# A change to a kernel

A Trainium2 kernel in raw Bass. Each change is traced through the code before it is run; then its result is given, and at the end why.

## The inputs

From the reference program:

~~~python
D_MODEL = 1024
BATCH = 1
SEQ = 256
DEPTH = 2
GRID_W = 64
CTX_LEN = 256
N_EVEN = (DEPTH + 1) // 2
N_ODD = DEPTH // 2
HEAD_DIM = 64
ATTN_HEADS = 8
KV_HEADS = 2
GQA_GROUP = ATTN_HEADS // KV_HEADS
WINDOW = 128
ATTN_BLOCK = 128
ROPE_BASE = 10000.0
GMLP_GROUPS = 8
GMLP_DIM = 64
CHUNK = 128
Q_W = ATTN_HEADS * HEAD_DIM
KV_W = KV_HEADS * HEAD_DIM
A_W = GMLP_GROUPS * GMLP_DIM
IN_W = Q_W + 2 * KV_W + 2 * A_W
MIX_W = Q_W + A_W
POOL_WINDOWS = (2, 4, 8, 16)
POOL_GROUPS = 4
POOL_DIM = D_MODEL // POOL_GROUPS
PEER_HEADS = 8
PEER_NKEYS = 128
PEER_EXPERTS = PEER_NKEYS * PEER_NKEYS
PEER_TOPK = 16
PEER_DKEY = 256
PEER_DHALF = PEER_DKEY // 2
PEER_BLOCK = 128
N_MOD = 6
EPS = 1e-6
N_HEADS = D_MODEL // HEAD_DIM
SB_HEADS = N_HEADS // 4
DIL_HEADS = N_HEADS - SB_HEADS
DIL_PATTERNS = ((128, 1), (512, 4), (2048, 16))
DIL_GROUP_HEADS = DIL_HEADS // len(DIL_PATTERNS)
OUT_WIDTH = (SB_HEADS + DIL_GROUP_HEADS) * HEAD_DIM
BLOCK = 128
N_BUCKETS = 32
D_FF = 2816
def setup_inputs(seed=0):
    out = dict(first_inputs(seed))
    for name, value in second_inputs(seed + 1).items():
        if name != "x":
            out[name + "_2"] = value
    return out
def setup_inputs(seed=0):
    import zlib
    import numpy as np
    out = dict(_drawn_inputs(seed))
    spreads = {}
    factors = {'norm1_g': 3.052,
     'attn_sink': 64.0,
     'gmlp_b_s': 4.895,
     'pool_scale': 5.198,
     'attn_q_norm_2': 8.0,
     'attn_k_norm_2': 8.0,
     'rw_w1_2': 8.0,
     'rw_w2_2': 8.0,
     'rw_a0_2': 2.88,
     'rw_a1_2': 3.211,
     'rw_a2_2': 3.201,
     'rw_kk_2': 28.752,
     'rw_lnx_b_2': 23.297,
     'rw_lnx_g_2': 2.943}
    for name, (base, spread) in spreads.items():
        noise = np.random.default_rng([zlib.crc32(name.encode()), seed]).standard_normal(out[name].shape)
        drawn = base * np.exp(spread * noise) if base else spread * noise
        out[name] = __import__('jax').numpy.asarray(drawn.astype(out[name].dtype))
    for name, factor in factors.items():
        out[name] = (out[name] * factor).astype(out[name].dtype)
    return out
~~~

## The kernel

This version passes the check below. Parts that the changes do not touch are left out, as marked.

~~~python
import contextlib
import numpy as np
import concourse.bass as bass
from concourse import mybir
F32 = mybir.dt.float32
U32 = mybir.dt.uint32
F32R = mybir.dt.float32r
ALU = mybir.AluOpType
ACT = mybir.ActivationFunctionType
AX = mybir.AxisListType.X
P = 128
SEQ = 256
NT = SEQ // P
D = 1024
KD = D // P
# ... lines 16 to 18 left out
HD = 64
# ... lines 20 to 23 left out
GROUPS = 8
# ... lines 25 to 30 left out
BLK = 256
# ... lines 32 to 36 left out
TRIANGLE = 3 * P
RH = 16
C = 32
CH = P // C
SLOTS = 6
# ... lines 42 to 55 left out
    same = (pi[:, None] // C) == (pi[None, :] // C)
    quarter = HD // 4
    inv = np.power(np.float32(10000.0), -np.arange(quarter, dtype=np.float32) / np.float32(quarter))
    row, col = (t // 64).astype(np.float32), (t % 64).astype(np.float32)
# ... lines 60 to 85 left out
    half = N_BUCKETS // 2
# ... lines 87 to 103 left out
        self.sem, self.n = nc.alloc_semaphore(name), 0
    def up(self, ins, by=1):
        ins.then_inc(self.sem, by)
        self.n += by
        return self.n
class Kit:
    def __init__(self, nc, dram):
        self.nc, self.dram, self.counts, self.taken = nc, dram, {}, 0
        self.bank = [nc.alloc_psum_tensor(f"bank{i}", [P, 512], F32) for i in range(8)]
        self.step = {e: Count(nc, f"{e}_step") for e in ("dve", "act", "pool")}
# ... lines 114 to 120 left out
    def dve(self, ins):
        self.nc.vector.wait_ge(self.step["dve"].sem, self.step["dve"].up(ins))
    def pool(self, ins):
        self.nc.gpsimd.wait_ge(self.step["pool"].sem, self.step["pool"].up(ins))
    def act(self, ins):
        self.nc.scalar.wait_ge(self.step["act"].sem, self.step["act"].up(ins))
    def roots(self, act, jobs):
        ready, made = self.count("variance_ready"), self.count("root_made")
        for i, (dst, src) in enumerate(jobs):
            act.wait_ge(ready.sem, made.n + 1)
            made.up(self.nc.scalar.activation(dst, src, ACT.Sqrt))
    def keep_clock(self, bank, times, cols=slice(0, 512)):
        for _ in range(times):
            self.nc.tensor.matmul(bank[:, cols], self.busy[:, 0:P], self.busy[:, cols], start=True, stop=True)
    def load(self, eng, dst, src, slow=False):
        self.count("loaded").up(eng.dma_start(dst, src, allow_slow_non_contiguous=slow), 16)
class Weights:
    def __init__(self, kit):
        nc = kit.nc
        self.ring = nc.alloc_sbuf_tensor("weight_ring", [P, SLOTS, 2048], F32)
# ... lines 141 to 167 left out
        self.kit, self.dram = kit, dram
# ... lines 169 to 179 left out
        self.at = {"multiply": 0, "add": 0, "fetch": 0, "accumulate": 0, "half": HALF_SLOTS}
        self.done = []
    def place(self, ring, half_ring, sums, lines, cwide):
        self.ring, self.half_ring, self.sums, self.lines, self.cwide = ring, half_ring, sums, lines, cwide
# ... lines 184 to 302 left out
def opening(kit, dram, rows, bias, xc, hcT, x_hi, x_lo, junk, sc, gains, first_halves):
# ... lines 304 to 307 left out
    copied, made = kit.count("first_part_copied"), kit.count("first_columns_sb_lowered")
# ... lines 309 to 316 left out
    with kit.sb("ss", [P, 3, 2 * NT]) as ss, kit.sb("first_rows", [P, 2, BLK]) as part, \
            kit.sb("columns", [P, 5 * KD]) as cols, kit.sb("c_silu", [P, 2, KD]) as cs, nc.Block() as block:
        tiles = [x[:, 0], x[:, 1], xc[:, 0], xc[:, 1]]
# ... lines 320 to 393 left out
        def _(dve):
# ... lines 395 to 422 left out
            dve.wait_ge(made.sem, 2)
# ... lines 424 to 446 left out
def first_block(kit, dram, rows, vec, bias, shared):
# ... lines 448 to 454 left out
    with contextlib.ExitStack() as stack:
# ... lines 456 to 469 left out
        heads = late[:, 0:NT * nqk * HD].rearrange("p (t n) -> p t n", t=NT)
# ... lines 471 to 485 left out
        bank = lambda b: kit.bank[b % 2][:, :].rearrange("p (t n) -> p t n", t=2)
# ... lines 487 to 491 left out
        with nc.Block() as block:
# ... lines 493 to 749 left out
            def _(dve):
# ... lines 751 to 831 left out
                def add_gated(j):
                    dve.wait_ge(W.multiplied, b0 + nb + j + 1)
                    cols = slice(j * BLK, (j + 1) * BLK)
# ... lines 835 to 919 left out
def experts(kit, dram, rows, vec, late_bias, shared):
# ... lines 921 to 938 left out
        for hh in range(first, PH):
# ... lines 940 to 973 left out
    sums = lambda j: [kit.bank[pair(j) + half] for half in range(2)]
    jobs = [(T, k) for T in range(NT) for k in (0, 4)]
    J = GROUP_HEADS
    with kit.sb("rows", [P, ROW_SLOTS, 2 * D]) as ring, kit.sb("keysT", [P, 2, P]) as keysT, \
# ... lines 978 to 988 left out
        top, ftop, fpart, row = halves(small[:, 0]), halves(small[:, 1]), pairs(small[:, 2]), pairs(small[:, 3])
# ... lines 990 to 994 left out
        wide = kit.hT[:].rearrange("p k n -> p (k n)")
# ... lines 996 to 1096 left out
        def _(pe):
# ... lines 1098 to 1127 left out
            def spread_row(n):
# ... lines 1129 to 1137 left out
                rowed.up(nc.tensor.matmul(kit.bank[3][:, :], kit.ones[here, 0:P], stage[here, :], start=True, stop=True,
                                          tile_position=(32 * (part + n % 2), 0)))
# ... lines 1140 to 1153 left out
            def pool(T):
                pe.wait_ge(normed.sem, n0 + (3 if T else 5))
                W.wait(pe, b_bands)
                parts = ((mixed, 1), (edge_normed, 0)) if T else ((h[:, 0], 0), (mixed, 1))
                for k in range(KD):
                    for i, (a, s) in enumerate(parts):
                        mm = nc.tensor.matmul(kit.bank[k // 4][:, k % 4 * P:(k % 4 + 1) * P], a[:, k * P:(k + 1) * P],
                                              bands[:, k // 2, s, T * P:(T + 1) * P], start=(i == 0), stop=(i == 1))
                    if k % 4 == 3:
                        pooled.up(mm)
# ... lines 1164 to 1268 left out
        def _(act):
# ... lines 1270 to 1325 left out
            for j, (L, hh, T, k, kind) in enumerate(slots):
# ... lines 1327 to 1443 left out
                if j in NEXT_HIGH_AT:
# ... lines 1445 to 1447 left out
                    nc.scalar.copy((w_high, x_high)[i], W.ring[:, (b_next + i) % SLOTS, :]).then_inc(high_made.sem, 1)
# ... lines 1449 to 1453 left out
        def _(dve):
            step = kit.step["dve"]
# ... lines 1456 to 1463 left out
            def route(g):
# ... lines 1465 to 1468 left out
                for T in tiles:
                    dve.wait_ge(copied.sem, c0 + q + 1)
                    top16s(kit, dve, [(top[:, T, s], itop[:, T, s], sc[:, T, s], spare[:, T, s], 0) for s in range(2)])
                    dve.wait_ge(step.sem, step.n)
# ... lines 1473 to 1475 left out
                for T in tiles:
                    made = step.up(nc.vector.tensor_tensor(
# ... lines 1478 to 1480 left out
                    dve.wait_ge(step.sem, step.n)
# ... lines 1482 to 1516 left out
            def finish(T, last, factor):
                dve.wait_ge(summed.sem, su0 + last + 1)
                for half, bank in enumerate(sums(last)):
                    cols = slice(half * 512, (half + 1) * 512)
                    made = nc.vector.tensor_tensor(out[:, cols], bank[:, :], factor[:, cols], ALU.mult)
# ... lines 1522 to 1530 left out
            def mix(T):
# ... lines 1532 to 1535 left out
                for i in range(2):
                    cols = slice(i * 512, (i + 1) * 512)
                    made = nc.vector.tensor_tensor(out[:, cols], kit.bank[2 + i][:, :], pool_scale[:, cols], ALU.mult)
# ... lines 1539 to 1555 left out
            for j, (L, hh, T, k, kind) in enumerate(slots):
# ... lines 1557 to 1629 left out
                if c == 6:
                    inverse(0, 5)
                    made = modulate(h[:, 0], 0, gain1, shift1)
# ... lines 1633 to 1697 left out
def top16s(kit, dve, jobs):
    nc = kit.nc
    step = kit.step["dve"]
    last = [n for _, _, _, _, n in jobs]
    for stage in range(5):
        for j, (values, indices, data, spare, _) in enumerate(jobs):
            if last[j]:
                dve.wait_ge(step.sem, last[j])
# ... lines 1706 to 1728 left out
        self.squares, self.root, self.factor, self.half = (factors[:, i] for i in range(4))
        self.wide, self.spread = wide, spread
    def block(self, kit, g):
        return kit.weights.ring[:, g % SLOTS, :], self.high[g % SPLIT_SLOTS], self.low[g % SPLIT_SLOTS]
class Turn:
    def __init__(self, kit, halves, gain, banks, pieces, behind=True):
        self.kit, self.halves, self.gain, self.banks, self.pieces, self.behind = kit, halves, gain, banks, pieces, behind
# ... lines 1736 to 1751 left out
        for T, k in self.pieces[i]:
# ... lines 1753 to 1766 left out
    def square(self, act, T, junk):
        if self.behind:
            act.wait_ge(self.added.sem, self.a0 + max(i for i, piece in enumerate(self.pieces) if any(t == T for t, _ in piece)) + 1)
        self.kit.act(self.kit.nc.scalar.activation(junk, self.kit.x[:, T], ACT.Square, accum_out=self.halves.squares[:, T:T + 1]))
    def root(self, act):
        self.kit.nc.scalar.activation(self.halves.root, self.halves.squares, ACT.Sqrt, scale=1.0 / D, bias=self.kit.eps) \
# ... lines 1773 to 1775 left out
        ins = self.kit.nc.vector.reciprocal(self.halves.factor, self.halves.root)
# ... lines 1777 to 1784 left out
class SplitBlocks:
    def __init__(self, kit, halves, nb):
        self.kit, self.halves, self.nb, self.b0 = kit, halves, nb, kit.weights.used
# ... lines 1788 to 1796 left out
    def make_high(self, act, b, reg=None):
# ... lines 1798 to 1801 left out
        self.kit.nc.scalar.copy(hi, w).then_inc(self.high_made.sem, 1)
# ... lines 1803 to 1806 left out
class FeedForward(SplitBlocks):
# ... lines 1808 to 1813 left out
        self.scaled, self.silued, self.ready, self.steps, self.placed, self.spread, self.done = (
            kit.count(n) for n in ("cat_written_gate_scaled", "silued", "cat_low_hidden_ready", "projected_hidden_steps", "factor_placed", "factor_spread",
                                   "mod_sum_added_quarter_summed"))
# ... lines 1817 to 1845 left out
    def up_products(self, pe, f, reg=None, late=None):
        nc, W, halves = self.kit.nc, self.kit.weights, self.halves
        for v in range(2):
            b = self.up_block(f, v)
            self.wait(pe, self.split.sem, self.p0 + b + 1, reg, 6)
            if f > 1 or f == 1 and not self.apart:
                self.wait(pe, self.steps.sem, self.m0 + 4 * (f - 1) + v + 1, reg, 8)
            elif f == 1 and self.spread_bank in (2 * v, 2 * v + 1):
                pe.wait_ge(self.steps.sem, self.m0 + 1)
            w_hi, w_lo = self.shaped(b, KD)
            order = [(s, k) for k in range(KD) for s in range(2)] if f == 0 else [(s, k) for s in range(2) for k in range(KD)]
            for s, k in order:
# ... lines 1858 to 1862 left out
                cols = slice(s * P, (s + 1) * P)
# ... lines 1864 to 1867 left out
    def down_product(self, pe, f, T, half, last=False):
# ... lines 1869 to 1878 left out
        for T in range(NT):
# ... lines 1880 to 1883 left out
        kit, nc = self.kit, self.kit.nc
        self.up_products(pe, 0, late=late)
        pe.wait_ge(self.placed.sem, self.pl0 + 1)
        for T in range(NT):
# ... lines 1888 to 1933 left out
        kit, nc, halves = self.kit, self.kit.nc, self.halves
        dve.wait_ge(self.turn.factored.sem, self.turn.f0 + 1)
        nc.vector.tensor_scalar(halves.half, halves.factor, 0.5, None, ALU.mult)
        for T in range(NT):
            ins = nc.vector.tensor_scalar(halves.spread[:, T, :], kit.ident, halves.factor[:, T:T + 1], None, ALU.mult)
        ins.then_inc(self.placed.sem, 1)
    def scale_gate(self, dve, f, reg=None):
# ... lines 1941 to 1947 left out
        self.wait(dve, self.steps.sem, self.m0 + 4 * f + 1, reg, 8)
        nc.vector.tensor_tensor(gate, gate, self.halves.wide.unsqueeze(1).to_broadcast([P, 2, SEQ]), ALU.mult) \
            .then_inc(self.scaled.sem, 1)
    def lift_low(self, act, f, v, reg=None):
        self.wait(act, self.kit.weights.multiplied, self.b0 + self.up_block(f, v) + 1, reg, 6)
        if v == 1 and f > 0:
            self.wait(act, self.steps.sem, self.m0 + 4 * (f - 1) + 3, reg, 8)
# ... lines 1955 to 1958 left out
    def join(self, dve, f, v, out, reg):
# ... lines 1960 to 1963 left out
        ins.then_inc(self.steps.sem, 1)
    def make_hidden(self, dve, f, reg=None):
# ... lines 1966 to 1969 left out
        self.wait(dve, self.steps.sem, self.m0 + 4 * f + 2, reg, 8)
        self.wait(dve, self.silued.sem, self.s0 + f + 1, reg, 2)
        nc.vector.tensor_tensor(self.gate[:, f % 2], self.gate[:, f % 2], self.lift[:], ALU.mult).then_inc(self.steps.sem, 1)
        self.wait(dve, self.steps.sem, self.m0 + 4 * f + 3, reg, 8)
        nc.vector.tensor_copy(flat(self.hid), self.gate[:, f % 2]).then_inc(self.steps.sem, 1)
        self.wait(dve, self.steps.sem, self.m0 + 4 * f + 4, reg, 8)
# ... lines 1976 to 1995 left out
        T, half = q % 2, q // 2
# ... lines 1997 to 2001 left out
        return self.kit.nc.vector.scalar_tensor_tensor(out=xs, in0=self.kit.bank[4 + 2 * T + half][:, :],
                                                       scalar=self.halves.half[:, T:T + 1], in1=xs, op0=ALU.mult, op1=ALU.add)
def halves_of(kit, stack, shared=()):
# ... lines 2005 to 2029 left out
        for T, k in [(T, k) for k in range(KD) for T in range(NT)] if b == 0 else [(T, k) for T in range(NT) for k in range(KD)]:
# ... lines 2031 to 2042 left out
        for T in range(NT):
# ... lines 2044 to 2048 left out
        for T in range(NT):
# ... lines 2050 to 2053 left out
class Attention:
# ... lines 2055 to 2060 left out
        self.kit, self.halves, self.project = kit, halves, project
# ... lines 2062 to 2065 left out
        self.steps, self.mask = sb("steps", [P, 3, P], F32R), sb("mask", [P, TRIANGLE], F32R)
        self.sq = sb("sq", [P, 8, HD])
        self.st, self.gmax, self.rows = sb("st", [P, 3, 8]), sb("gmax", [P, 8, DIL_GROUPS]), sb("rows", [P, 4, 8])
# ... lines 2069 to 2088 left out
        self.at = {}
# ... lines 2090 to 2098 left out
    def side(self, j):
        return slice(j % 2 * HD, (j % 2 + 1) * HD)
# ... lines 2101 to 2106 left out
    def issue(self, sp):
        kit = self.kit
        kit.load(sp, self.gains[:, 0:2], kit.dram["head_gains"])
        scratch = kit.dram["bias_scratch"]
# ... lines 2111 to 2139 left out
        for hh in range(SB_HEADS):
# ... lines 2141 to 2149 left out
        bank = self.kit.bank[hh % 2]
        after, ones, ident = (self.steps[:, i] for i in range(3))
# ... lines 2152 to 2165 left out
        bank = self.kit.bank[self.SCORE_BANKS[n % 4]]
# ... lines 2167 to 2170 left out
    def mix(self, pe, n):
# ... lines 2172 to 2175 left out
        for kt in range(NT):
            v_high, v_low = (v[:, kt, g, j // 2 * P:(j // 2 + 1) * P] for v in (self.v_high, self.v_low))
            queries, cols = slice(kt * P, SEQ), slice(kt * SEQ, (kt + 2) * P if kt == 0 else TRIANGLE)
# ... lines 2179 to 2182 left out
    def stick_mix(self, pe):
        for hh in range(SB_HEADS):
            pe.wait_ge(self.exped.sem, self.at["exped"] + 8 + hh + 1)
            out = self.kit.bank[1][self.side(hh), hh // 2 * SEQ:(hh // 2 + 1) * SEQ]
            for kt in range(NT):
                cols = slice(0, SEQ) if kt == 0 else slice(SEQ, TRIANGLE)
# ... lines 2189 to 2212 left out
        for hh in range(SB_HEADS):
# ... lines 2214 to 2216 left out
        for hh in range(SB_HEADS):
# ... lines 2218 to 2220 left out
        for hh in range(SB_HEADS):
# ... lines 2222 to 2233 left out
        for hh in range(SB_HEADS):
# ... lines 2235 to 2247 left out
    def prepare(self, dve, l0):
        nc, kit = self.kit.nc, self.kit
# ... lines 2250 to 2253 left out
        nc.vector.tensor_tensor(self.gains[:, 2:3], self.gains[:, 0:1], self.gains[:, 1:2], ALU.mult).then_inc(self.made.sem, 1)
    def squares(self, dve, i):
        nc, kit = self.kit.nc, self.kit
# ... lines 2257 to 2262 left out
        nc, kit = self.kit.nc, self.kit
# ... lines 2264 to 2282 left out
        nc, kit = self.kit.nc, self.kit
# ... lines 2284 to 2292 left out
        self.kit.nc.vector.scalar_tensor_tensor(out=lg, in0=z, scalar=0.0, in1=lg, op0=ALU.max, op1=ALU.add).then_inc(self.softened.sem, 1)
# ... lines 2294 to 2313 left out
def second_block_start(kit, dram, shared):
# ... lines 2315 to 2320 left out
    made = kit.count("columns_ready")
    m0 = made.n
    made.n += 1
    with contextlib.ExitStack() as stack:
# ... lines 2325 to 2328 left out
        row = work[:, 1024:2048]
# ... lines 2330 to 2342 left out
        with nc.Block() as block:
# ... lines 2344 to 2401 left out
            def _(act):
# ... lines 2403 to 2417 left out
                act.wait_ge(made.sem, m0 + 1)
# ... lines 2419 to 2432 left out
                for i in range(project.nb):
# ... lines 2434 to 2441 left out
                    if 1 <= i <= 8:
                        if i == 1:
                            act.wait_ge(attention.made.sem, attention.at["made"] + 1)
# ... lines 2445 to 2474 left out
            def _(dve):
# ... lines 2476 to 2491 left out
                nc.vector.tensor_tensor(gain[:], kit.gains[:, 0], kit.gains[:, 6], ALU.mult).then_inc(made.sem, 1)
                dve.wait_ge(made.sem, m0 + 1)
# ... lines 2494 to 2572 left out
    with sb("R", [P, NT, D]) as R:
        with sb("K", [P, NT, D]) as K, sb("V", [P, NT, D]) as V, sb("A", [P, NT, D]) as A, \
                sb("KK", [P, NT, D]) as KK, sb("G", [P, NT, D]) as G, sb("bonus", [P, NT, RH]) as bonus, \
# ... lines 2576 to 2583 left out
def project_mixes(kit, dram, R, K, V, A, KK, L, G, rs):
    nc, W = kit.nc, kit.weights
    x, h, hT = kit.x, kit.h, kit.hT
    b0, slots, nb, per = W.used, 2, 12, 4
# ... lines 2588 to 2601 left out
    made, squared, ready, rooted = (kit.count(n) for n in ("keys_raw", "keys_squared", "variance_ready", "root_made"))
    m0 = rooted.n
    with kit.sb("mix_high", [P, 2, KD, SEQ], F32R) as x_hi, kit.sb("mix_low", [P, 2, KD, SEQ], F32R) as x_lo, \
# ... lines 2605 to 2645 left out
        def _(act):
# ... lines 2647 to 2667 left out
            for b in range(1, nb + slots):
# ... lines 2669 to 2681 left out
                if b == nb - 1:
                    for T in range(NT):
                        act.wait_ge(made.sem, T + 1)
# ... lines 2685 to 2745 left out
def heads(a):
    return a.rearrange("p (h d) -> p h d", d=HD)
def wide(row, n=HD):
    return row.unsqueeze(2).to_broadcast([P, row.shape[1], n])
def wkv(kit, dram, R, K, V, A, KK, L, G, wide_in, rows, chunks, Kd, turned1, twa, tgb, st, bonus, PC):
    nc, W = kit.nc, kit.weights
    CT, NS, HALF = NT * CH, NT * RH, 8 * HD
    rate = float(np.exp(-0.5))
    chunk = lambda c: slice(c * C, (c + 1) * C)
    other = lambda c: chunk(c + 1 - c % 2 * 2)
    pair = lambda c: slice(c // 2 * 2 * C, c // 2 * 2 * C + 2 * C)
    side = lambda hh: slice(hh % 2 * HD, (hh % 2 + 1) * HD)
    cols = lambda hh: slice(hh * HD, (hh + 1) * HD)
    by_tile = lambda a: a.rearrange("p (t n) -> p t n", t=NT)
    slot = lambda i: W.ring[:, (i + SLOTS // 2) % SLOTS, :]
    up, down, before, rest = (by_tile(slot(i)) for i in (3, 1, 2, 0))
    Ad, XE, XO, WU, KN = up, up, L, rest, rest
    own = lambda c: XE if c % 2 == 0 else XO
# ... lines 2764 to 2768 left out
    ln, g2, g2b, tg = turned1[:].rearrange("p a k n -> p a (k n)"), Kd[:, 0], Kd[:, 1], twa
    xw, xa = (a[:].rearrange("p t (a n) -> p (t a) n", n=SEQ) for a in (A, L))
    scratch = by_tile(slot(4))
    KV = W.ring[:, SLOTS // 2 + 1:SLOTS // 2 + 3, :].rearrange("p s (c n) -> p (s c) n", c=4)
    XT, terms = (slot(4)[:, i * C * C:(i + 1) * C * C].rearrange("p (j t) -> p j t", j=C) for i in range(2))
    sy = slot(5)[:, 0:C * C].rearrange("p (j t) -> p j t", j=C)
    inv = slot(5)[:, C * C:2 * C * C].rearrange("p (u t) -> p u t", t=C)
# ... lines 2776 to 2789 left out
    k_state, a_state, bonus_read = (kit.count(n) for n in ("k_state", "a_state", "bonus_products"))
    within, within_out, kv, kv_out = (kit.count(n) for n in ("within_made", "within_copied", "kv_made", "kv_copied"))
    made, made_act, made_dve = kit.count("w_made"), kit.count("w_copied_act"), kit.count("w_copied_dve")
    read, filled, written, grown, shown = (kit.count(n) for n in ("state_read", "u_filled", "state_products", "state_grown", "state_shown"))
    shared, drained, first_done = kit.count("u_shared"), kit.count("shares_drained"), kit.count("first_tile_done")
    with kit.sb("arT", [P, NT, 2 * KD, 5, C]) as arT, \
# ... lines 2796 to 2817 left out
                count.up(eng((KT if name == "k" else BT)[T][:, k:k + 4], plain(bank)))
        def wait_placed(eng, j, half):
            if (j, half) in on_act:
                eng.wait_ge(placed.sem, on_act.index((j, half)) + 1)
            else:
# ... lines 2823 to 2829 stand in the diff
        quarter = lambda a, q: a[:, q // 2, q % 2 * 512:(q % 2 + 1) * 512]
        steps = [(n, n // CH, n % CH) for n in range(CT)]
        @block.sync
        def _(sp):
            for i, row in enumerate((dram["rw_ka_2"], dram["rw_rk_2"].rearrange("e h d -> e (h d)"))):
                rows_in.up(sp.dma_start(rows[:, i], bcast(row, D)), 16)
            rows_in.up(sp.dma_start(chunks[:], dram["chunks"]), 16)
            for T in range(NT):
                sp.wait_ge(within_out.sem, 4 * (T + 1))
                sp.wait_ge(masked_k.sem, 2 * NT)
                for c in range(CH):
                    own_in.up(sp.dma_start(GV[chunk(c), T], own(c)[other(c), T]), 16)
            for i, name in enumerate(("rw_lnx_g_2", "rw_lnx_b_2")):
                late_in.up(sp.dma_start(ln[:, i], bcast(dram[name], D)), 16)
            sp.wait_ge(bonus_read.sem, NT)
            late_in.up(sp.dma_start(g2, dram["rw_g2_2"][0, 0:P]), 16)
# ... lines 2846 to 2852 stand in the diff
        def _(pe):
            pe.wait_ge(low_in.sem, 32)
            for k in range(KD):
                mw = nc.tensor.matmul(kit.bank[0][0:64, 0:SEQ], w1in[:, k], xw[:, k], start=(k == 0), stop=(k == KD - 1))
                ma = nc.tensor.matmul(kit.bank[1][64:P, 0:SEQ], a1in[:, k], xa[:, k], start=(k == 0), stop=(k == KD - 1))
# ... lines 2858 to 2860 left out
            for T in range(NT):
                tokens = slice(T * P, (T + 1) * P)
                for i in range(2):
                    half = slice(i * 512, (i + 1) * 512)
# ... lines 2865 to 2879 left out
            def flip(j):
                name, T = jobs[j]
                src, sem = {"r": (R, r_scaled), "a": (Ad, a_scaled), "kk": (KK, kk_scaled), "k": (Kd, k_scaled)}[name]
# ... lines 2883 to 2935 left out
            for T in range(NT):
                pe.wait_ge(k_state.sem, T + 1)
                pe.wait_ge(within_out.sem, 4 * (T + 1))
                for hh in range(RH):
                    for c in range(CH):
                        mm = nc.tensor.matmul(kit.bank[own_banks[T][c]][side(hh), hh // 2 * HD:(hh // 2 + 1) * HD], K[chunk(c), T, cols(hh)],
                                              V[chunk(c), T, cols(hh)], start=True, stop=True, tile_position=(c * C, hh % 2 * HD))
                kv.up(mm)
            def w2(T, b, halves=(0, 1)):
                for half in halves:
                    for hh in range(8 * half, 8 * half + 8):
                        for c in range(CH):
                            mm = nc.tensor.matmul(kit.bank[b + half][chunk(c), hh % 8 * HD:(hh % 8 + 1) * HD],
# ... lines 2949 to 2961 stand in the diff
                        pe.wait_ge((made_act, made_dve)[g].sem, 1)
                    else:
                        pe.wait_ge(filled.sem, 4 * (T * CH + c - 1) + 2 * g + 2)
                    for hh in range(8 * g, 8 * g + 8):
                        mm = nc.tensor.matmul(kit.bank[4 + g][side(hh), hh % 8 // 2 * HD:(hh % 8 // 2 + 1) * HD], A[chunk(c), T, cols(hh)],
                                              WU[chunk(c), T, cols(hh)], start=True, stop=True, tile_position=(c * C, hh % 2 * HD))
# ... lines 2968 to 3027 stand in the diff
            for half in range(2):
                share(1, half, (CH - 1,))
            pe.wait_ge(innered.sem, 6)
            pe.wait_ge(late_in.sem, 16 * 7)
            pe.wait_ge(shown.sem, 4 * (CT - 1))
            for i in range(2):
                half = slice(i * 512, (i + 1) * 512)
                for T in range(NT):
                    nc.tensor.matmul(kit.bank[2 * T + i][:, :], tg[:, T * P:(T + 1) * P], g2[:, half], start=True, stop=False)
                for j in range(4):
                    to = slice(j % 2 * 64, j % 2 * 64 + 64)
# ... lines 3039 to 3042 left out
        def _(act):
# ... lines 3044 to 3080 left out
            act.wait_ge(summed.sem, 9)
            exped.up(nc.scalar.activation(PC[:].rearrange("p k t c -> p (k t c)"), kit.bank[2][:, 0:KD * CT], ACT.Exp, scale=-rate))
            for T in range(NT):
                for half in range(2):
                    act.wait_ge(within.sem, 2 * T + half + 1)
# ... lines 3086 to 3092 stand in the diff
            def evacuate(n, dst, src):
# ... lines 3094 to 3101 stand in the diff
                    act.wait_ge(grown.sem, 2 * n - 1 + g)
# ... lines 3103 to 3121 stand in the diff
                act.wait_ge(centred.sem, c0 + T + 1)
                squared.up(nc.scalar.activation(K[:, T], R[:, T], ACT.Square))
                act.wait_ge(ready.sem, m0 + T + 1)
                rooted.up(nc.scalar.activation(st[:, T, 3], st[:, T, 2], ACT.Sqrt))
        @block.vector
        def _(dve):
            step, add, mul = kit.dve, ALU.add, ALU.mult
            tt, stt = nc.vector.tensor_tensor, nc.vector.scalar_tensor_tensor
# ... lines 3130 to 3186 left out
            for i in range(C - 1):
                n, later = C - 1 - i, XT[:, 0:i + 1, i + 1:]
                step(tt(terms[:, 0:i + 1, 0:n], XT[:, 0:i + 1, i].unsqueeze(2).to_broadcast([P, i + 1, n]),
                        sy[:, i, i + 1:].unsqueeze(1).to_broadcast([P, i + 1, n]), mul))
                ins = tt(later, later, terms[:, 0:i + 1, 0:n], add)
                step(ins)
                if i in (4, 10):
                    mask(GK, P, 2 * NT, masked_k, i // 10, 0 if i == 10 else 6)
                if i == 14:
                    for T in range(NT):
                        dve.wait_ge(exped.sem, 12 + 2 * T)
                        k_state.up(tt(K[:, T], K[:, T], rest[:, T], mul))
# ... lines 3199 to 3205 stand in the diff
            def grow(n):
                for g in range(2):
                    if n:
                        dve.wait_ge(carried.sem, 2 * (n - 1) + g + 1)
# ... lines 3210 to 3242 stand in the diff
                centred.up(tt(heads(R[:, T]), heads(R[:, T]), wide(st[:, T, 0]), ALU.subtract))
            def variance(T):
                dve.wait_ge(squared.sem, c0 + T + 1)
                step(nc.vector.tensor_reduce(st[:, T, 1], heads(K[:, T]), AX, add))
                ready.up(nc.vector.tensor_scalar(st[:, T, 2], st[:, T, 1], 1.0 / HD, GN_EPS, mul, add))
            def normalise(T):
                dve.wait_ge(rooted.sem, m0 + T + 1)
                step(nc.vector.reciprocal(st[:, T, 3], st[:, T, 3]))
                step(tt(heads(R[:, T]), heads(R[:, T]), wide(st[:, T, 3]), mul))
                step(tt(R[:, T], R[:, T], ln[:, 0], mul))
                step(tt(R[:, T], R[:, T], V[:, T], add))
            def apply_gate(T):
                for i in range(2):
# ... lines 3256 to 3262 stand in the diff
            for i in range(2):
                h = slice(i * HALF, (i + 1) * HALF)
                dve.wait_ge(shared.sem, 5 + i)
                ins = tt(R[:, 1, h], Y[:, 1, h], kit.bank[6 + i][:, :], add)
            step(ins)
# ... lines 3268 to 3274 left out
        def _(pool):
            cleared.up(nc.gpsimd.memset(XT, 0.0))
            pool.wait_ge(cleared.sem, 1)
            cleared.up(nc.gpsimd.memset(slot(4)[:, 0:C * C:C + 1], 1.0))
            pool.wait_ge(within_out.sem, 4 * NT)
            cleared.up(nc.gpsimd.memset(Y[chunk(0), 0, :], 0.0))
            gtt = nc.gpsimd.tensor_tensor
            pool.wait_ge(kv_out.sem, CT)
            for n in range(1, CT - 1):
                for g in range(2):
# ... lines 3285 to 3302 stand in the diff
    t0, i0, o0 = turned.n, high.n, low.n
    jobs = [(T, k) for T in range(NT) for k in (0, 4)]
    turned.n += len(jobs)
    high.n += len(jobs)
    low.n += len(jobs)
    with contextlib.ExitStack() as stack:
# ... lines 3309 to 3319 left out
        with nc.Block() as block:
            @block.sync
            def _(sp):
# ... lines 3323 to 3325 left out
                for q, piece in enumerate(QUARTERS):
                    T, half = piece[0][0], q // 2
                    cols = slice(half * 512, (half + 1) * 512)
# ... lines 3329 to 3354 left out
            def _(act):
                blocks.make_high(act, 0)
                for j, (T, k) in enumerate(jobs):
                    act.wait_ge(turned.sem, t0 + j + 1)
                    nc.scalar.copy(place(r_hi, T, k), source(j)).then_inc(high.sem, 1)
# ... lines 3360 to 3395 left out
    W.add([blocks[i] for i in IN_ORDER])
# ... lines 3397 to 3405 left out
    W.add([blocks[i] for i in ATTENTION_ORDER])
# ... lines 3407 to 3414 left out
def build(nc, dram, out):
    kit = Kit(nc, dram)
    kit.x = nc.alloc_sbuf_tensor("x_res", [P, NT, D], F32)
    kit.h = nc.alloc_sbuf_tensor("h", [P, NT, D], F32)
    kit.hT = nc.alloc_sbuf_tensor("hT", [P, KD, SEQ], F32)
    kit.ones = nc.alloc_sbuf_tensor("ones", [P, P], F32)
    kit.eps = nc.alloc_sbuf_tensor("eps", [P, 1], F32)[:]
    kit.gains = nc.alloc_sbuf_tensor("gain_columns", [P, 7, KD], F32)
    kit.consts = nc.alloc_sbuf_tensor("const_table", [P, sum(n for _, n in CONST_PARTS)], F32)
    at = {}
    o = 0
    for name, n in CONST_PARTS:
        at[name] = kit.consts[:, o:o + n]
        o += n
    kit.pick = at["pick"]
    kit.ident, kit.after, kit.lt, kit.le, kit.ends, kit.iota16 = (at[n] for n in ("ident", "after", "lt", "le", "ends", "iota16"))
# ... lines 3431 to 3438 left out
    with kit.sb("halves_a", [P, 2, 2048], F32R) as halves_a, kit.sb("halves_b", [P, 2, 2048], F32R) as halves_b:
        shared = (halves_a, halves_b)
# ... lines 3441 to 3460 left out
def kernel(**inputs):
# ... lines 3462 to 3504 left out
    heads = _np.stack([_np.tile(inputs[n].reshape(-1), 2) for n in ("attn_q_norm_2", "attn_k_norm_2")], 1)
# ... lines 3506 to 3518 left out
~~~

## The check

Each version is built for the chip and then run in the instruction-level simulator with its race detector on. The run must end, and the outputs must be finite and agree with the reference within bounds. A version can fail by a data race, a semaphore race, a deadlock, NaN or inf, wrong values, a read of memory that it has not written, or a refusal by the build. The simulator fills memory that was never written with NaN and refuses most reads of bytes that still belong to an earlier tile.

## Change 1, to the kernel above

~~~diff
--- before.py
+++ after.py
@@ -2823,7 +2823,9 @@
                 eng.wait_ge(placed_dve.sem, j - 2)
         own_banks = ((2, 3, 4, 5), (0, 1, 6, 7))
         w1_part = lambda T, c: arT[:, T, c // 2::2, c % 2 * 3, :]
-        by_pair = lambda c: kit.bank[c][:, 0:KD * C].rearrange("p (k t) -> p k t", t=C)
+        part_bank = lambda T, c: 6 + c % 2 if T else (6, 6, 7, 7)[c]
+        part_at = lambda T, c: KD * C if (T, c) == (0, 3) else 0
+        by_pair = lambda T, c: kit.bank[part_bank(T, c)][:, part_at(T, c):part_at(T, c) + KD * C].rearrange("p (k t) -> p k t", t=C)
         spread = lambda bank: kit.bank[bank][:, :].rearrange("p (x f t) -> p x f t", f=2, t=C)
         plain = lambda bank: kit.bank[bank][:, :].rearrange("p (n t) -> p n t", n=4)
         in_group = lambda a, g, i: a.rearrange("p (b i d) -> p b i d", i=2, d=HD)[:, 4 * g:4 * g + 4, i]
@@ -2846,7 +2848,7 @@
             for j in range(4):
                 late_in.up(sp.dma_start(g2b[32 * j:32 * j + 32, :], dram["rw_g2_2"][0, P:160]), 16)
             sp.wait_ge(shared.sem, 6)
-            sp.wait_ge(first_done.sem, 1)
+            sp.wait_ge(first_done.sem, 2)
             sp.wait_ge(grown.sem, 2 * (CT - 1))
             W.issue(sp, W.used + SLOTS)
         @block.tensor
@@ -2949,13 +2951,22 @@
                                                   inv[chunk(c), T * RH + hh, :], own(c)[chunk(c), T, cols(hh)], start=True, stop=True,
                                                   tile_position=(c * C, c * C))
                     made.up(mm)
-            def w1(T, chunks_of, b):
-                for hh in range(RH):
-                    for i, c in enumerate(chunks_of):
-                        mm = nc.tensor.matmul(kit.bank[b + i][side(hh), hh // 2 * C:(hh // 2 + 1) * C], KK[chunk(c), T, cols(hh)],
+            def w2_piece(half, piece):
+                for hh in range(8 * half + 4 * piece, 8 * half + 4 * piece + 4):
+                    for c in range(CH):
+                        mm = nc.tensor.matmul(kit.bank[6 + half][chunk(c), hh % 8 * HD:(hh % 8 + 1) * HD],
+                                              inv[chunk(c), RH + hh, :], own(c)[chunk(c), 1, cols(hh)], start=True, stop=True,
+                                              tile_position=(c * C, c * C))
+                if piece == 1:
+                    made.up(mm)
+            def w1(T, chunks_of, heads_of=range(RH)):
+                for hh in heads_of:
+                    for c in chunks_of:
+                        mm = nc.tensor.matmul(by_pair(T, c)[side(hh), hh // 2, :], KK[chunk(c), T, cols(hh)],
                                               inv[chunk(c), T * RH + hh, :], start=True, stop=True,
                                               tile_position=(c * C, hh % 2 * HD))
-                made.up(mm)
+                if heads_of[-1] == RH - 1:
+                    made.up(mm)
             def write(T, c):
                 for g in range(2):
                     if (T, c) == (0, 0):
@@ -2968,60 +2979,79 @@
                     written.up(mm)
             def carry(half):
                 nc.tensor.matmul(kit.bank[6 + half][:, :], kit.ident, GV[:, 1, half * HALF:(half + 1) * HALF], start=True, stop=True)
-            def share(T, half, chunks_of):
-                for hh in range(8 * half, 8 * half + 8):
+            def share(T, half, chunks_of, heads_of=range(8)):
+                for hh in (8 * half + i for i in heads_of):
                     for c in chunks_of:
                         mm = nc.tensor.matmul(kit.bank[6 + half][chunk(c), hh % 8 * HD:(hh % 8 + 1) * HD],
                                               GA[chunk(c), T * RH + hh, C:], WU[chunk(c), T, cols(hh)],
                                               start=(T == 0), stop=True, tile_position=(c * C, c * C), skip_group_check=True)
-                shared.up(mm)
+                if heads_of[-1] == 7:
+                    shared.up(mm)
+            def beside_fill(n):
+                if n == 1:
+                    w2_piece(0, 0)
+                if n in (2, CT - 1):
+                    kit.keep_clock(kit.bank[4], 2)
+                if n == 3:
+                    pe.wait_ge(made_dve.sem, 3)
+                    w2_piece(1, 0)
+                if n == 4:
+                    pe.wait_ge(made_dve.sem, 4)
+                    w1(1, (2, 3), range(8))
+                if n == 5:
+                    pe.wait_ge(made_dve.sem, 5)
+                    share(0, 1, range(CH), range(4))
+                if n == 6:
+                    share(0, 0, range(CH), range(4))
+            def beside_growth(n):
+                if n == 1:
+                    w2_piece(0, 1)
+                if n == 2:
+                    pe.wait_ge(made_act.sem, 4)
+                    w1(1, (0, 1))
+                if n == 3:
+                    w2_piece(1, 1)
+                if n == 4:
+                    w1(1, (2, 3), range(8, RH))
+                if n == 5:
+                    share(0, 1, range(CH), range(4, 8))
+                if n == 6:
+                    share(0, 0, range(CH), range(4, 8))
             pe.wait_ge(kv_out.sem, CH)
-            kit.keep_clock(kit.bank[2], 8)
-            pe.wait_ge(kv_out.sem, CT)
+            kit.keep_clock(kit.bank[2], 2)
+            pe.wait_ge(kv_out.sem, CH + 2)
             pe.wait_ge(solved.sem, 1)
             w2(0, 6)
-            w1(0, range(CH), 0)
             pe.wait_ge(a_state.sem, NT)
             write(0, 0)
+            w1(0, (1, 2, 3))
+            pe.wait_ge(kv_out.sem, CT)
             for n, T, c in steps[1:]:
                 if n == 1:
-                    pe.wait_ge(made_act.sem, 3)
-                    pe.wait_ge(made_dve.sem, 3)
+                    pe.wait_ge(made_dve.sem, 2)
+                if n in (2, 3):
+                    pe.wait_ge(made_act.sem, n)
                 if n == CH:
                     pe.wait_ge(made_act.sem, 5)
-                    pe.wait_ge(made_dve.sem, 5)
                 if n == CH + 2:
                     pe.wait_ge(made_act.sem, 6)
-                    pe.wait_ge(made_dve.sem, 6)
                 for g in range(2):
                     if n >= 2:
                         pe.wait_ge(shown.sem, 4 * (n - 2) + 2 * g + 2)
                     if g == 0:
-                        kit.keep_clock(kit.bank[0], 3, slice(256, 512))
+                        kit.keep_clock(kit.bank[0], 2)
                     pe.wait_ge(grown.sem, 2 * n - 1 + g)
                     for hh in range(8 * g, 8 * g + 8):
                         mm = nc.tensor.matmul(kit.bank[2 * g + hh % 2][pair(c), hh % 8 // 2 * HD:(hh % 8 // 2 + 1) * HD],
                                               block_of(T, hh, c), S[side(hh), hh // 2, :], start=True, stop=True)
                     read.up(mm)
-                kit.keep_clock(kit.bank[4], 3, slice(256, 512))
-                if n == 1:
-                    w2(1, 6, (0,))
-                if n in (2, 3):
-                    pe.wait_ge(made_act.sem, n + 2)
-                    pe.wait_ge(made_dve.sem, n + 2)
-                    w1(1, (0, 1) if n == 2 else (2, 3), 6)
-                if n == CH:
-                    pe.wait_ge(made_act.sem, 6)
-                    pe.wait_ge(made_dve.sem, 6)
-                if n in (CH, CH + 1):
-                    share(0, n - CH, range(CH))
+                beside_fill(n)
                 if n < CT - 1:
                     write(T, c)
-                if n == 1:
-                    w2(1, 6, (1,))
-            pe.wait_ge(drained.sem, 2)
+                beside_growth(n)
             pe.wait_ge(own_in.sem, 16 * CT)
-            for half in range(2):
+            for half in (1, 0):
+                pe.wait_ge(drained.sem, 2 - half)
                 carry(half)
                 share(1, half, range(CH - 1))
             pe.wait_ge(filled.sem, 4 * (CT - 1))
@@ -3086,7 +3116,7 @@
                     for i, dst in enumerate((XE, XO)):
                         within_out.up(nc.scalar.copy(dst[:, T, half * HALF:(half + 1) * HALF],
                                                      kit.bank[own_banks[T][2 * i + half]][:, :]))
-            for n, T, c in steps:
+            for n, T, c in steps[:CH] + [steps[CH + c] for c in (2, 3, 0, 1)]:
                 act.wait_ge(kv.sem, T + 1)
                 kv_out.up(nc.scalar.copy(KV[:, n], kit.bank[own_banks[T][c]][:, :]))
             act.wait_ge(a_state.sem, NT)
@@ -3094,8 +3124,8 @@
                 act.wait_ge(made.sem, n)
                 made_act.up(nc.scalar.copy(dst, src))
             evacuate(1, WU[:, 0, 0:HALF], kit.bank[6][:, :])
-            for c in (0, 2):
-                evacuate(3, w1_part(0, c), by_pair(c))
+            for c in (2, 3):
+                evacuate(3, w1_part(0, c), by_pair(0, c))
             act.wait_ge(cleared.sem, 3)
             for n, T, c in steps[1:]:
                 for g in range(2 if n < CT - 1 else 0):
@@ -3103,19 +3133,23 @@
                     for k in range(4 * g, 4 * g + 4):
                         ins = nc.scalar.activation(part[:, k], S[:, k], ACT.Copy, scale=PC[:, k, T, c:c + 1])
                     parted.up(ins)
-                if n == 1:
+                if n == 2:
                     evacuate(4, WU[:, 1, 0:HALF], kit.bank[6][:, :])
-                if n in (2, 3):
-                    evacuate(4 + n, w1_part(1, 2 * n - 4), by_pair(6))
+                if n == 3:
+                    evacuate(5, w1_part(1, 0), by_pair(1, 0))
+                if n == 5:
+                    evacuate(7, w1_part(1, 2), by_pair(1, 2))
+                if n == CT - 1:
+                    act.wait_ge(shared.sem, 2)
+                    drained.up(nc.scalar.copy(KV[:, 0], kit.bank[6][:, :]))
                 for g in range(2):
                     act.wait_ge(read.sem, 2 * (n - 1) + g + 1)
                     for i in range(2):
                         shown.up(nc.scalar.copy(in_group(Y[chunk(c), T], g, i),
                                                 kit.bank[2 * g + i][other(c), 0:4 * HD].rearrange("p (b d) -> p b d", d=HD)))
-                if n in (CH, CH + 1):
-                    i = n - CH
-                    act.wait_ge(shared.sem, i + 1)
-                    drained.up(nc.scalar.copy(KV[:, i], kit.bank[6 + i][:, :]))
+                if n == CH + 1:
+                    act.wait_ge(shared.sem, 1)
+                    drained.up(nc.scalar.copy(KV[:, 1], kit.bank[7][:, :]))
             for a in (tg, tgb):
                 innered.up(nc.scalar.activation(a[:], a[:], ACT.Sigmoid))
             for T in range(NT):
@@ -3199,7 +3233,6 @@
             solved.up(nc.vector.transpose(inv.rearrange("p u t -> p t u"), XT.rearrange("p j t -> p t j")))
             for T in range(NT):
                 a_state.up(tt(A[:, T], A[:, T], rest[:, T], mul))
-            dve.wait_ge(a_state.sem, NT)
             def evacuate(n, dst, src):
                 dve.wait_ge(made.sem, n)
                 made_dve.up(nc.vector.tensor_copy(dst, src))
@@ -3210,33 +3243,34 @@
                     dve.wait_ge(written.sem, 2 * n + g + 1)
                     grown.up(tt(S[:, 4 * g:4 * g + 4], KVp[:, n, 4 * g:4 * g + 4],
                                 kit.bank[4 + g][:, 0:4 * HD].rearrange("p (a v) -> p a v", v=HD), add))
-            for T in range(NT):
-                bonus_read.up(tt(scratch[:, T], R[:, T], Kd[:, T], mul))
-            dve.wait_ge(bonus_read.sem, NT)
-            for T in range(NT):
-                ins = tt(scratch[:, T], scratch[:, T], rows[:, 1], mul)
-            step(ins)
             def weigh(T):
+                dve.wait_ge(bonus_read.sem, T + 1)
+                step(tt(scratch[:, T], scratch[:, T], rows[:, 1], mul))
                 bonus_read.up(nc.vector.tensor_reduce(bonus[:, T], heads(scratch[:, T]), AX, add))
+            dve.wait_ge(a_state.sem, NT)
+            bonus_read.up(tt(scratch[:, 0], R[:, 0], Kd[:, 0], mul))
             evacuate(2, WU[:, 0, HALF:], kit.bank[7][:, :])
-            weigh(0)
-            for c in (1, 3):
-                evacuate(3, w1_part(0, c), by_pair(c))
+            bonus_read.up(tt(scratch[:, 1], R[:, 1], Kd[:, 1], mul))
             dve.wait_ge(kv_out.sem, CT)
             grow(0)
+            evacuate(3, w1_part(0, 1), by_pair(0, 1))
             for n, T, c in steps[1:]:
+                if n == 3:
+                    evacuate(5, w1_part(1, 1), by_pair(1, 1))
+                if n == CH:
+                    evacuate(6, WU[:, 1, HALF:], kit.bank[7][:, :])
+                    dve.wait_ge(made_dve.sem, 4)
+                if n == CH + 1:
+                    evacuate(7, w1_part(1, 3), by_pair(1, 3))
                 for g in range(2):
                     dve.wait_ge(read.sem, 2 * (n - 1) + g + 1)
                     for i in range(2):
                         rows_of = in_group(WU[chunk(c), T], g, i)
                         filled.up(tt(rows_of, kit.bank[2 * g + i][chunk(c), 0:4 * HD].rearrange("p (b d) -> p b d", d=HD), rows_of, add))
-                if n in (2, 3):
-                    evacuate(4 + n, w1_part(1, 2 * n - 3), by_pair(7))
                 if n < CT - 1:
                     grow(n)
-                if n == 1:
-                    weigh(1)
-                    evacuate(5, WU[:, 1, HALF:], kit.bank[7][:, :])
+                if n <= NT:
+                    weigh(n - 1)
             def centre(T):
                 step(nc.vector.tensor_reduce(st[:, T, 0], heads(R[:, T]), AX, add))
                 step(nc.vector.tensor_scalar(st[:, T, 0], st[:, T, 0], 1.0 / HD, None, mul))
@@ -3256,7 +3290,7 @@
                     half = slice(i * 512, (i + 1) * 512)
                     dve.wait_ge(outer.sem, 8 + i + 1)
                     tt(R[:, T, half], R[:, T, half], kit.bank[2 * T + i][:, :], mul)
-            dve.wait_ge(first_done.sem, 1)
+            dve.wait_ge(first_done.sem, 2)
             centre(0)
             variance(0)
             dve.wait_ge(shown.sem, 4 * (CT - 1))
@@ -3285,18 +3319,22 @@
                     a = slice(4 * g, 4 * g + 4)
                     pool.wait_ge(parted.sem, 2 * (n - 1) + g + 1)
                     carried.up(gtt(KVp[:, n, a], KVp[:, n, a], part[:, a], ALU.add))
-                if n <= NT:
-                    pool.wait_ge(bonus_read.sem, NT + n)
-                    kit.pool(gtt(heads(V[:, n - 1]), heads(V[:, n - 1]), wide(bonus[:, n - 1]), ALU.mult))
-                if n in (CH - 1, CH):
+                if n in (2, 3):
+                    pool.wait_ge(bonus_read.sem, n + 1)
+                    kit.pool(gtt(heads(V[:, n - 2]), heads(V[:, n - 2]), wide(bonus[:, n - 2]), ALU.mult))
+                if n == CH:
                     pool.wait_ge(late_in.sem, 16 * 7)
-                    kit.pool(gtt(V[:, n - CH + 1], V[:, n - CH + 1], ln[:, 1], ALU.add))
+                    kit.pool(gtt(V[:, 0], V[:, 0], ln[:, 1], ALU.add))
                 if n == CH + 1:
                     pool.wait_ge(shown.sem, 4 * (CH - 1))
                     pool.wait_ge(own_in.sem, 16 * CT)
                     kit.pool(gtt(R[:, 0], Y[:, 0], GV[:, 0], ALU.add))
+                if n == CH + 2:
+                    pool.wait_ge(drained.sem, 1)
+                    first_done.up(gtt(R[:, 0, HALF:], R[:, 0, HALF:], KV[:, 1], ALU.add))
+                    kit.pool(gtt(V[:, 1], V[:, 1], ln[:, 1], ALU.add))
             pool.wait_ge(drained.sem, 2)
-            first_done.up(gtt(R[:, 0], R[:, 0], KV[:, 0:2].rearrange("p c n -> p (c n)"), ALU.add))
+            first_done.up(gtt(R[:, 0, 0:HALF], R[:, 0, 0:HALF], KV[:, 0], ALU.add))
 def mix_out_to_end(kit, dram, R, out):
     nc, W, x = kit.nc, kit.weights, kit.x
     turned, high, low, stored = (kit.count(n) for n in ("turned", "turned_high", "turned_out_dve", "stored"))
~~~

### Trace

1. Hunks in order.
- `part_bank`/`part_at`/`by_pair(T, c)`: the w1 products move into banks 6 and 7, 256 columns each.
- sync: `first_done` threshold goes 1 to 2.
- PE helpers: `w2_piece`, `w1` with a head range, `share` with a head range, `beside_fill`, `beside_growth`.
- PE sequence: `kv_out` thresholds, `write(0, 0)` before w1, w1 for chunks 1 to 3 only, new `made_*` waits, full-width `keep_clock`, tail order (1, 0).
- ACT: `kv_out` order, evacuation places, drains swapped.
- DVE: bonus products, `weigh`, evacuations; `first_done` 2.
- Pool: V and R updates re-timed, with two `first_done` increments.

2. Is `made` consistent? `w2(0, 6)` gives 1, 2; `w1(0, (1, 2, 3))` gives 3; growth(1) 4; growth(2) 5; growth(3) 6; growth(4) 7, since `heads_of[-1] == RH - 1` holds for `range(8, RH)`. ACT evacuates at 1, 3, 3, 4, 5, 7, so `made_act` runs to 6. DVE evacuates at 2, 3, 5, 6, 7, so `made_dve` runs to 5. PE at n=1 needs w1 (0,1): `made_dve` 2. At n=2 and 3 it needs `made_act` 2 and 3. n=4 needs `made_act` 5; n=5 has `made_dve` 3 from fill(3); n=6 needs `made_act` 6; n=7 has `made_dve` 5 from fill(5). Every threshold matches its producer.

3. Can these waits form a cycle? fill(3) waits `made_dve` 3: DVE does it at the head of n=3, after `grow(2)`, which needs `write` of n=2; `made` 5 was raised in growth(2). fill(4) needs DVE's `evacuate(6)` from growth(3). fill(5) needs `evacuate(7)` from growth(4). growth(2) waits `made_act` 4: ACT at n=2 first needs `grown` 3 and 4, from `grow(1)`. ACT at n=5 waits `shared` 1 after its shown copies, and growth(5) needs nothing later from ACT. At n=7 it waits `shared` 2, raised in growth(6). No cycle appears.

4. Is w1 chunk 0 of tile 0 missed? PE's state reads use `block_of` only for `steps[1:]`. `block_of` is left out, but a 64-column operand for c=1 pairs with `c % 2 * 3` slot 3, and slot 0 belongs to chunk 0, whose incoming state is zero. The body is not printed, so nothing more is claimed.

5. Are banks 6 and 7 reused too early? `w2(0, 6)` follows `kv_out` >= 6; ACT's order now copies chunks 2 and 3 of tile 1 (banks 6, 7) fifth and sixth. `write(0, 0)` waits `made_act` 1 and `made_dve` 1 before w1 overwrites those banks. fill(1) overwrites bank 6 after `made_dve` 2. growth(2) writes banks 6 and 7 after `made_act` 4, which includes both bank 7 evacuations. fill(3) writes bank 7 after `made_dve` 3. fill(4) writes both after `made_act` 5 and `made_dve` 4. fill(5) takes bank 7 after `made_dve` 5; fill(6) takes bank 6 after `made_act` 6. Evacuations put ACT and DVE on different banks each time. Cross-engine access is ordered.

6. Does full-width `keep_clock(kit.bank[0], 2)` hit live sums in columns 0:256? At n, `shown` >= 4(n-2)+2 covers ACT's copies out of bank 0 for step n-1. DVE's reads: `write` at n-1 waited `filled` >= 4(n-2)+4, all of step n-1. At n=1, `kv_out` >= CT covers bank 0. For bank 4 at n=2, `grown` >= 4 means `grow(1)` has read it; at n=7, `grown` 14 covers `grow(6)`. Closed by those waits.

7. Shares and drains. `shared` reaches 1 for half 1 (bank 7) and 2 for half 0. ACT drains bank 7 to `KV[:, 1]` and bank 6 to `KV[:, 0]`. The PE tail waits `2 - half`: 1 for bank 7, 2 for bank 6, before `carry`. Final shares give 5 and 6 in half order, as DVE's `5 + i` expects. KV slots 0 and 1 are free: ACT has waited `grown` 9 and 10 by n=5, beyond `grow(1)`.

8. Bonus and pool. `bonus_read` is 1, 2 by products, 3 by weigh(0) at n=1, 4 by weigh(1) at n=2; Pool waits 3 and 4 at n=2 and 3. The sync load over `Kd` still waits 2, after both products. `scratch` shares slot 4 with XT; the products follow `solved` and the `a_state` wait. Pool n=6 exists in `range(1, CT - 1)`. R's second half is added after `drained` 1, the first after 2, so `first_done` 2 means both, and the V updates have their own `kit.pool` waits. Sound.

9. Now the PE's own concurrency in w1. `w1(0, (1, 2, 3))` runs, for each head, c=1, 2, 3 with `tile_position=(c * C, hh % 2 * HD)`. The row tiles are 32, 64 and 96. For hh=0 the outputs are partitions 0:64: c=1 into bank 6 columns 0:32, c=2 into bank 7 columns 0:32, c=3 into bank 7 columns 256:288, since `part_bank(0, 2)` and `part_bank(0, 3)` are both 7. For hh=1 they are partitions 64:128, banks unchanged; at hh=15 the columns are 224:256 and 480:512 of bank 7. Thus row tiles 64 and 96 write the same bank and the same quadrants back to back. Does queue order suffice? The Trainium skill's "PSUM — Partial Sum Buffer" says TensorE writes from different row tiles may not access one bank × quadrant at the same time; it reports a collision error, or silently wrong sums for very small matmuls, and leaves ordering to software. "TensorE: Matmul & The Clock Gate" states matmuls on different tiles run concurrently, starting about 4 ns apart. Disjoint columns do not help, because the bank is the unit. No wait stands between c=2 and c=3.

10. Do the other tiled products share the fault? `w2`, `w2_piece` and `share` use position `(c * C, c * C)` with output `chunk(c)`: different quadrants. `write` uses one row tile per step. The state read uses bank `2 * g + hh % 2`, so its two 64-row sides never share a bank. kv uses one bank per chunk. The replaced w1 used `kit.bank[b + i]`, one bank per chunk. `w1(1, ...)` still puts c even in 6 and c odd in 7. Only tile 0's chunks 2 and 3 lose that separation.

11. Weighing: semaphore counts, cross-engine reuse, drains and the V/R updates close. What remains is bank 7 shared by row tiles 64 and 96, issued in pairs for all 16 heads on every schedule. The conflict is clear by the hardware rule; the remaining doubt is whether the check orders PE writes by queue. The forecast is a PSUM bank conflict in w1 for tile 0.

Verdict before the run: it fails with a data race (chance of passing: 45 in 100).

### Result

The version failed with a data race.

~~~text
PsumBankConflict: PSUM bank conflict (core 0): PE WRITE(bank7) and the earlier PE WRITE(bank7) both use PSUM bank 7, partitions 0-31, and nothing orders them: the earlier instruction is PE instruction #8315 and engine PE is only synchronized with PE instructions through #8297. PSUM collision: two Tensor Engine matmuls from different row tiles (stationary operands at SBUF partitions 64 and 96, tiling mode 32x64) write the same PSUM bank quadrant (partitions 0-63 and 0-63) without ordering. The PE array runs different row tiles of one tiling mode concurrently; on trn2 this is NRT error 1004 (PSUM_COLLISION) at 4 or more fp32 columns per matmul and silently wrong sums at 1-2 columns.
Prior Instruction I-19895 :  PE Matmult out=[dt.float32@bank7_set:[[512, 64], [1, 32]]] in=[dt.float32@weight_ring_set+791552:[[12288, 32], [1, 32]], dt.float32@removal_74_set+131072:[[2048, 32], [1, 64]]] start_tensor_calc=True stop_tensor_calc=True tile_size=(32, 64) tile_position=(64, 0) 
Current Instruction I-19896 :  PE Matmult out=[dt.float32@bank7_set+256:[[512, 64], [1, 32]]] in=[dt.float32@weight_ring_set+1184768:[[12288, 32], [1, 32]], dt.float32@removal_74_set+196608:[[2048, 32], [1, 64]]] start_tensor_calc=True stop_tensor_calc=True tile_size=(32, 64) tile_position=(96, 0) 
~~~

## Trying a fix

Step 9 found this fault. The message's two PE writes are `w1(0, (1, 2, 3))` at c=2 and c=3: row tiles 64 and 96, `bank7` and `bank7_set+256`. Chunk 3 needs its own bank; bank 3 is free after `kv_out` 4, provided n=1 waits `made_act` 3.

~~~diff
--- before.py
+++ after.py
@@ -2824,7 +2824,6 @@
         own_banks = ((2, 3, 4, 5), (0, 1, 6, 7))
         w1_part = lambda T, c: arT[:, T, c // 2::2, c % 2 * 3, :]
-        part_bank = lambda T, c: 6 + c % 2 if T else (6, 6, 7, 7)[c]
-        part_at = lambda T, c: KD * C if (T, c) == (0, 3) else 0
-        by_pair = lambda T, c: kit.bank[part_bank(T, c)][:, part_at(T, c):part_at(T, c) + KD * C].rearrange("p (k t) -> p k t", t=C)
+        part_bank = lambda T, c: 6 + c % 2 if T else (6, 6, 7, 3)[c]
+        by_pair = lambda T, c: kit.bank[part_bank(T, c)][:, 0:KD * C].rearrange("p (k t) -> p k t", t=C)
         spread = lambda bank: kit.bank[bank][:, :].rearrange("p (x f t) -> p x f t", f=2, t=C)
         plain = lambda bank: kit.bank[bank][:, :].rearrange("p (n t) -> p n t", n=4)
@@ -3030,6 +3029,5 @@
                 if n == 1:
                     pe.wait_ge(made_dve.sem, 2)
-                if n in (2, 3):
-                    pe.wait_ge(made_act.sem, n)
+                    pe.wait_ge(made_act.sem, 3)
                 if n == CH:
                     pe.wait_ge(made_act.sem, 5)
~~~

Chunks 1, 2 and 3 of tile 0 now write banks 6, 7 and 3, so no two row tiles share a bank. Bank 3 was emptied before `kv_out` 4, and the state reads of n=1 reuse it only after ACT's third evacuation. That wait also covers the removed ones at n=2 and 3. ACT reaches it before its step loop, so no cycle arises. No count moves; the remaining risk is a later fault that the early stop hid. Chance of passing: 80 in 100.

The patched version passed the check.

The pass confirms that chunk 3 in bank 3, with `made_act` 3 before n=1, closes the conflict; the patched version was not run on a chip. The patch cures the fault. It gives up the packing of chunk 3 into bank 7 and the staggered `made_act` waits: the g=0 reads of n=1 use banks 0 and 1, yet now also wait for ACT's third evacuation. A wait before the g=1 reads would be enough for bank 3. The two hunks were not tested apart.

## Why change 1 failed

The rule is in the Trainium skill's "PSUM — Partial Sum Buffer" and in the message: different row tiles of one tiling mode must not write one bank and quadrant together, disjoint columns included. Queue order does not help, because the array runs row tiles concurrently. Before the change, `kit.bank[b + i]` gave each chunk of one `w1` call its own bank.

The fault is real on the chip too: at 32 columns per matmul, both sources give error 1004.

The trace in hindsight. Step 9 decided it, and the message bears it out. Step 11's open doubt, whether the check takes PE queue order as enough, is settled: it does not for different row tiles of one tiling mode on one bank and quadrant. Step 4 rested on the left-out `block_of`; the patched version also skips chunk 0 of tile 0, so its simulator run does not object to that. The counts of steps 2 and 7 recount correctly (`made` to 7, `made_act` to 6, `made_dve` to 5, `shared` to 6), and the patch leaves them as they are.

To carry over. When a change packs outputs of row-tiled matmuls into fewer PSUM banks, list row tile, tiling mode, bank and partitions of the matmuls; two row tiles of one tiling mode on one bank and quadrant need a wait or an explicit drain between them even when their columns are disjoint. When an output moves to another bank, recheck which engine empties that bank before its next write.
